# A change to a kernel

A Trainium2 kernel in Tile. Each change is traced through the code before it is run; then its result is given, and at the end why.

## The inputs

From the reference program:

~~~python
D_MODEL = 1024
BATCH = 1
SEQ = 1024
DEPTH = 1
N_META = 16
ATTN_WIDTH = D_MODEL // 2
SSM_WIDTH = D_MODEL - ATTN_WIDTH
N_ATTN_HEADS = 4
QK_DIM = ATTN_WIDTH // N_ATTN_HEADS // 2
V_DIM = 2 * QK_DIM
ROT_DIM = QK_DIM // 4
ROPE_THETA = 500000.0
SSM_GROUP = 16
N_SSM_GROUPS = SSM_WIDTH // SSM_GROUP
SSM_STATE = 64
D_FF = -(-8 * D_MODEL // (3 * 256)) * 256
Q_BLOCK = 128
EPS = 1e-6
QK_COLS = N_ATTN_HEADS * QK_DIM
V_COLS = N_ATTN_HEADS * V_DIM
IN_COLS = 4 * QK_COLS + V_COLS + SSM_WIDTH
_first_inputs = first_inputs
_narrow_inputs = first_inputs
D_PLE = 256
RET_HEAD_DIM = 128
RET_WIDTH = D_MODEL // 2
RET_HEADS = RET_WIDTH // RET_HEAD_DIM
RET_CHUNK = 128
RWKV_HEAD_DIM = 64
RWKV_WIDTH = D_MODEL - RET_WIDTH
RWKV_HEADS = RWKV_WIDTH // RWKV_HEAD_DIM
DECAY_LORA = 64
AAA_LORA = 64
GATE_LORA = 128
D_FF_2 = ((8 * D_MODEL + 3 * 256 - 1) // (3 * 256)) * 256
RET_COLS = 4 * RET_WIDTH
RWKV_COLS = 3 * RWKV_WIDTH + DECAY_LORA + AAA_LORA + GATE_LORA
def setup_inputs(seed=0):
    out = dict(first_inputs(seed))
    for name, value in second_inputs(seed + 1).items():
        if name != "x":
            out[name + "_2"] = value
    return out
def setup_inputs(seed=0):
    import zlib
    import numpy as np
    out = dict(_drawn_inputs(seed))
    spreads = {}
    factors = {}
    for name, (base, spread) in spreads.items():
        noise = np.random.default_rng([zlib.crc32(name.encode()), seed]).standard_normal(out[name].shape)
        drawn = base * np.exp(spread * noise) if base else spread * noise
        out[name] = __import__('jax').numpy.asarray(drawn.astype(out[name].dtype))
    for name, factor in factors.items():
        out[name] = (out[name] * factor).astype(out[name].dtype)
    return out
~~~

## The kernel

This version passes the check below. Parts that the changes do not touch are left out, as marked.

~~~python
import itertools
import math
from contextlib import ExitStack
import numpy as np
import concourse.bass as bass
import concourse.tile as tile
from concourse import mybir
F32 = mybir.dt.float32
F32R = mybir.dt.float32r
AF = mybir.ActivationFunctionType
ALU = mybir.AluOpType
AX = mybir.AxisListType
PSUM = bass.MemoryType.PSUM
DRAM = bass.MemoryType.DRAM
NT = 8
RS = [62] * 12 + [97] * 4
PJ = 14
OE = 24
NH = 14
CHN, SON, PRN, FIL = 22, 43, 26, 1.0
S5N, S5A = 300, 1000
GLN = 16
HC, HS, HP = 200, 200, 200
H5, HA, HW, HG = 0, 100, 0, 0
P1B, SCX, ATB = 1, 1, 2
STG = "st"
W2B = 1
QB, QTB, QKB, ATN = 14, 1, 1, 400
WK = 4, 2
WV = 4, 1
VKN, QLD, ATI = 350, 45, 20
SCB, TRB = 3, 1
QLP, AMA, OCE, CMP, CMT = 1, 1, 0, 3, 0
NEG = -float(2.0**100)
CDEC = math.exp(-0.5)
GAMMA = [1.0 - 2.0 ** (-5.0 - h) for h in range(4)]
class Builder:
    def __init__(self, tc, I, out):
        self.tc, self.nc, self.I, self.out = tc, tc.nc, I, out
        self.n = 0
        self.top = ExitStack()
        self.const = self.pool("const", 1)
        self.dram = self.top.enter_context(tc.tile_pool(name="dram", bufs=1, space=DRAM))
        self.S = {}
        for name, shape in SCRATCH:
            self.S[name] = self.t(self.dram, shape, tag=name)
        self.C = {}
    def pool(self, name, bufs=1, space=None, stack=None, side=None):
        kw = {"space": space} if space else {}
        if side:
            kw["side"] = side
        return (stack or self.top).enter_context(
            self.tc.tile_pool(name=name, bufs=bufs, reuse_waits="tile", **kw))
    def t(self, pool, shape, dt=F32, tag=None, bufs=None):
        self.n += 1
        kw = {"bufs": bufs} if bufs else {}
        return pool.tile(list(shape), dt, tag=tag, name=f"{tag}_{self.n}", **kw)
    def load_const(self, name, pool=None):
        src = self.I[name]
        c = self.t(pool or self.const, src.shape, tag="c_" + name)
        self.nc.sync.dma_start(c, src)
        if pool is None:
            self.C[name] = c
        return c
    def split(self, hi, lo, src, hi_eng=None):
        self.nc.scalar.activation(hi, src, AF.Copy)
        self.nc.vector.tensor_tensor(lo, src, hi, ALU.subtract)
    def wpool(self, name, units, raws, stack, side=None):
        pw = self.pool(name, units, None, stack, side)
        return pw, raws
    def wunit(self, src, ws=None):
        pw, raws = ws or self.ws
        with self.tc.high_priority(HW) if HW else ExitStack():
            raw = self.t(pw, [128, 1024], F32, "raw", raws)
            self.nc.sync.dma_start(raw, src)
            hi = self.t(pw, [128, 1024], F32R, "w")
            lo = self.t(pw, [128, 1024], F32R, "w")
            self.split(hi, lo, raw)
        return hi, lo
    def mm3(self, out, l, r, start, stop):
        mm = self.nc.tensor.matmul
        mm(out, l[0], r[0], start=start, stop=False)
        mm(out, l[0], r[1], start=False, stop=False)
        mm(out, l[1], r[0], start=False, stop=stop)
    def rsqrt(self, pool, ss, n, eps, rows=128, tag="rs"):
        nc = self.nc
        w = ss.shape[-1]
        ms = self.t(pool, [128, w], tag=tag + "m")
        r = self.t(pool, [128, w], tag=tag)
        nc.gpsimd.tensor_scalar(ms[:rows], ss[:rows], 1.0 / n, eps, ALU.mult, ALU.add)
        nc.gpsimd.tensor_tensor(r[:rows], ms[:rows], self.half[:rows, 0:w], ALU.pow)
        return r
    def norm_T(self, st, get_x, gain, hT, pstr, free=None, between=None):
        for grp in range(2):
            for _ in self.norm_half(grp, st, get_x, gain, [x[grp] for x in hT], pstr, "tr", free, grp and between):
                pass
    def norm_half(self, grp, st, get_x, gain, hT, pstr, tag, free=None, between=None):
# ... lines 98 to 121 left out
    def h_half(self):
        return [tuple(self.t(self.ph, [128, 512], F32R, "h") for _ in range(2)) for _ in range(8)]
    def new_hT(self):
        h = [self.h_half() for _ in range(2)]
        return [(h[0][k], h[1][k]) for k in range(8)]
    def ffn(self, hT, w, acc, fresh, pf, ps):
        nc = self.nc
        W, F = {}, {}
        def load(grp):
            for f in (2 * grp, 2 * grp + 1):
                W["up", f] = [self.wunit(w[f, j]) for j in range(2)]
        def up(f, n):
            pg = self.t(ps, [128, 512], tag="g", bufs=2)
            pu = self.t(ps, [128, 512], tag="u", bufs=2)
            for pp, ww in zip((pg, pu), W["up", f]):
                for k in range(8):
                    kc = slice(128 * k, 128 * k + 128)
                    self.mm3(pp, (ww[0][:, kc], ww[1][:, kc]), hT[k][n], k == 0, k == 7)
            s = self.t(pf, [128, 512], tag="s", bufs=2)
            nc.scalar.activation(s, pg, AF.Silu)
            v = self.t(pf, [128, 512], tag="v", bufs=2)
            nc.vector.tensor_tensor(v, s, pu, ALU.mult)
            fh = self.t(pf, [128, 512], F32R, "fh", 6)
            fl = self.t(pf, [128, 512], F32R, "fl", 6)
            self.split(fh, fl, v)
            F[f, n] = fh, fl
# ... lines 148 to 164 left out
        for grp in range(11):
            load(grp)
            f = 2 * grp
            if grp == 0:
                todo = [(up, f, 0), (up, f + 1, 0), (up, f, 1), (up, f + 1, 1)]
            elif grp < 10:
                todo = [(down, grp - 1, 0), (down, grp - 1, 1), (up, f, 0), (up, f, 1), (up, f + 1, 0), (up, f + 1, 1)]
            else:
                todo = [(down, 9, 0), (down, 9, 1), (up, f, 0), (up, f + 1, 0), (down, 10, 0), (up, f, 1), (up, f + 1, 1), (down, 10, 1)]
            for x in todo:
                x[0](*x[1:])
    def project_u(self, px, between):
        nc, C, I = self.nc, self.C, self.I
# ... lines 178 to 183 left out
        with ExitStack() as s2:
# ... lines 185 to 189 left out
            def u_mm(o, l, k):
                ww = w[k // 2]
                wc = slice(512 * (k % 2), 512 * (k % 2) + 512)
                self.mm3(o, l, (ww[0][:, wc], ww[1][:, wc]), k == 0, k == 7)
            for half in range(2):
                hc = slice(512 * half, 512 * half + 512)
                if half:
# ... lines 197 to 202 left out
                    gm = self.t(pp, [128, 8, 16], tag="gm")
                    nc.vector.tensor_tensor(gm, mraw, g[:, 0:8].unsqueeze(2).to_broadcast([128, 8, 16]), ALU.mult)
                    self.split(mh, ml, gm)
                    msq = self.t(pp, [128, 8, 16], tag="msq")
                    nc.scalar.activation(msq, mraw, AF.Square)
                    pu = [self.t(ps, [128, 512], tag="u", bufs=6) for t in range(4)]
                    pm = self.t(ps, [128, 512], tag="um")
                for k in range(8):
                    raw = self.t(pp, [128, 512], tag="xraw", bufs=3)
# ... lines 212 to 244 left out
                if half:
                    e = self.t(pp, [128, 512], tag="ue", bufs=2)
                    nc.scalar.activation(e[0:16], pm[0:16], AF.Copy, scale=self.mrs[0:16])
                    nc.sync.dma_start(self.S["um"], e[0:16])
                for t in range(4):
                    if half and t:
# ... lines 251 to 256 left out
    def xl(self, t, k):
        if t == 8:
            return self.mT[0][:, k], self.mT[1][:, k]
        hi, lo = self.xT[k][t // 4]
        c = slice(128 * (t % 4), 128 * (t % 4) + 128)
        return hi[:, c], lo[:, c]
    def xscale(self, t):
        return self.mrs[0:16] if t == 8 else self.xrs[t // 4][:, t % 4 : t % 4 + 1]
    def proj_tile(self, t, w, ps, out):
        rows = 16 if t == 8 else 128
        p = self.t(ps, [128, 512], tag="mm")[:, 0:256]
        for k in range(8):
            ww = w[k // 4]
            wc = slice(256 * (k % 4), 256 * (k % 4) + 256)
            self.mm3(p[0:rows], self.xl(t, k), (ww[0][:, wc], ww[1][:, wc]), k == 0, k == 7)
            yield
        out.append(p)
    def v_all(self, ps, pq):
        nc = self.nc
        for n in range(2):
            c = slice(256 * n, 256 * n + 256)
            vm = self.t(pq, [16, 256], tag="vm")
            w = [self.wunit(self.I["w_vqk"][n, j]) for j in range(2)]
            for t in list(range(NT)) + [8]:
                p = []
                yield from self.proj_tile(t, w, ps, p)
                nc.scalar.activation(vm if t == 8 else self.v[:, t, c], p[0][0:16] if t == 8 else p[0], AF.Copy, scale=self.xscale(t))
                yield
            nc.sync.dma_start(self.S["vm"][:, c], vm)
    def qk_tile(self, hp, q, t, w, ps, pq):
        nc = self.nc
        rows = 16 if t == 8 else 128
        p = []
        yield from self.proj_tile(t, w, ps, p)
        p = p[0]
        e = self.t(pq, [128, 4, 2, 64], tag="qk", bufs=2 if q else QKB)
        nc.scalar.activation(e[0:rows], p[0:rows].rearrange("p (g d) -> p g d", g=4).unsqueeze(2).to_broadcast([rows, 4, 2, 64]),
                             AF.Copy, scale=self.xscale(t))
        yield
        ev = e.rearrange("p g u d -> p (g u) d")[0:rows]
        x1, x2 = ev[:, :, 0:8], ev[:, :, 8:16]
        tab = self.C["rope"].rearrange("p (t s d) -> p t s d", t=9, s=2)[0:rows, t]
        cc = tab[:, 0].unsqueeze(1).to_broadcast([rows, 8, 8])
        ss = tab[:, 1].unsqueeze(1).to_broadcast([rows, 8, 8])
        m = [self.t(pq, [128, 8, 8], tag=f"rp{i}", bufs=1)[0:rows] for i in range(4)]
        for o, a, b in ((m[0], x1, cc), (m[1], x2, ss), (m[2], x2, cc), (m[3], x1, ss)):
# ... lines 303 to 316 left out
        else:
            c = slice(0, 16) if t == 8 else slice(16 + 128 * t, 144 + 128 * t)
            K = self.K[hp][:, :, c]
# ... lines 320 to 322 left out
    def qk_all(self, q, ps, pq):
        last = None
        for hp in range(2):
            w = [self.wunit(self.I["w_vqk"][2 + 2 * hp + 1 - q, j]) for j in range(2)]
            for t in ([] if q else [8]) + list(range(NT)):
                g = self.qk_tile(hp, q, t, w, ps, pq)
                yield from self.side(([(last, 1)] if last else []) + [(self.some(g, 10), 1)])
                last = g
        yield from last
    def score_bank(self, ps):
        self.nsc += 1
        more = self.sc_more and self.nsc % 3 == 0
        return self.t(self.sc_more if more else ps, [128, 512], tag="sc", bufs=2 if more else SCB)
    def attn_scores(self, hp, t, h, ps, pa, out):
# ... lines 337 to 343 left out
        nc.scalar.activation(qh, q, AF.Copy)
        (nc.gpsimd if QLP else nc.vector).tensor_tensor(ql, q, qh, ALU.subtract)
        yield
        P, R, S = [], [], []
# ... lines 348 to 391 left out
    def attn_values(self, i, hp, t, h, A, r0, ps, pa, st):
# ... lines 393 to 399 left out
        am = self.t(pa, [16, 128], tag="am", bufs=2)
        (nc.scalar.copy if AMA else nc.vector.tensor_copy)(am, pm[0:16, 0:128])
        yield
        vc = slice(128 * (2 * hp + h), 128 * (2 * hp + h) + 128)
# ... lines 404 to 422 left out
    def attn_close(self, hp, t, oc, ps, pa):
# ... lines 424 to 431 left out
        for h in range(2):
            (nc.gpsimd if OCE else nc.vector).tensor_scalar(oc[:, h], oc[:, h], rs[:, h : h + 1], 0.0, ALU.mult, ALU.add)
        yield
        pt = self.t(ps, [128, 4, 128], tag="tr", bufs=TRB)
# ... lines 436 to 442 left out
    def attn_all(self, ps, pa):
        order = [(hp, t, h) for hp in range(2) for t in range(NT) for h in range(2)]
        st = {}
        A = {}
        for i in range(len(order) + 4):
# ... lines 448 to 455 left out
            if i < len(order):
                A[i] = []
                hp, t, h = order[i]
                g.append((self.attn_scores(hp, t, h, ps, pa, A[i]), 9 + 4 * ((143 + 128 * t) // 512 + 1)))
            yield from self.side(g)
    def lam_consts(self):
        nc = self.nc
# ... lines 463 to 476 left out
    def phase_a(self):
        nc, I = self.nc, self.I
        A = ExitStack()
        X = ExitStack()
# ... lines 481 to 485 left out
        Z = {}
        with ExitStack() as sc:
            keep = self.pool("s5c", 1, None, sc, "right")
            with ExitStack() as s:
                self.ws = self.wpool("wA", 8, 2, s)
                tmp = self.pool("s5t", 1, None, s, "right")
                self.project_u(px, lambda: self.merge([(self.s5_params(keep, tmp, Z), 1)]))
                self.lam_consts()
            with ExitStack() as s:
# ... lines 495 to 513 left out
            self.ws = self.wpool("wQ", *WK, s)
            pq = self.pool("pq1", 1, stack=s)
            ps = self.pool("pqps1", 2, PSUM, s)
            qk = self.qk_all(1, ps, pq)
            self.merge([(self.some(qk, QLD), 1)])
            self.merge([(qk, 350), (self.upto(attn, ATI), ATN)])
        X.close()
        if SCX:
            self.sc_more = self.pool("scx", 1, PSUM, A)
        self.merge([(attn, 1)])
        A.close()
    def upto(self, gen, n):
        while self.attn_i < n and next(gen, 0) != 0:
            yield
    def cmul(self, eng, o, a, b, tmp, conj=False, eng2=None):
        t0, t1 = tmp[0:2]
        eng.tensor_tensor(t0, a[0], b[0], ALU.mult)
        eng.tensor_tensor(t1, a[1], b[1], ALU.mult)
        eng.tensor_tensor(o[0], t0, t1, ALU.add if conj else ALU.subtract)
        yield
        t0, t1 = tmp[-2:]
        (eng2 or eng).tensor_tensor(t0, a[0], b[1], ALU.mult)
        (eng2 or eng).tensor_tensor(t1, a[1], b[0], ALU.mult)
        eng.tensor_tensor(o[1], t1, t0, ALU.subtract if conj else ALU.add)
        yield
    def s5_params(self, keep, p, Z):
        nc = self.nc
        V = nc.vector
        TT = V.tensor_tensor
        prm = self.load_const("s5p", p)
        are, aim, ldt = (prm[:, 16 * i : 16 * i + 16] for i in range(3))
        N = iter(range(1000))
        def n(w=16):
            return self.t(p, [128, w], tag=f"sp{next(N)}")
        def cn(shape=(128, 16)):
            return tuple(self.t(p, shape, tag=f"sp{next(N)}") for _ in range(2))
        tmp = [self.t(p, [128, 128], tag=f"st{i}") for i in range(4)]
        def tm(shape):
            sz = int(np.prod(shape[1:]))
            out = []
            for x in tmp:
                v = x[:, 0:sz]
                if len(shape) == 3:
                    v = v.rearrange("p (a b) -> p a b", a=shape[1])
                out.append(v)
            return out
        def cm(o, a, b, shape=(128, 16), eng=None):
            yield from self.cmul(eng or V, o, a, b, tm(shape))
        dt = n(); mag = n(); ang = n(); k = n(); r = n(); ab = n()
        nc.scalar.activation(dt, ldt, AF.Exp)
# ... lines 564 to 576 left out
        E = {1: cn()}
# ... lines 578 to 582 left out
        yield
        pw = [self.t(keep, [128, 16, 9], tag=f"pw{i}") for i in range(2)]
        V.memset(pw[0][:, :, 0:1], 1.0)
        V.memset(pw[1][:, :, 0:1], 0.0)
        def P(a, b):
            return tuple(x[:, :, a:b] for x in pw)
        def bc(z, w):
            return tuple(x.unsqueeze(2).to_broadcast([128, 16, w]) if len(x.shape) == 2 else x.to_broadcast([128, 16, w]) for x in z)
        TT(pw[0][:, :, 1], mag, E[1][0], ALU.mult)
        TT(pw[1][:, :, 1], mag, E[1][1], ALU.mult)
        yield from cm(P(2, 3), P(1, 2), P(1, 2), (128, 16, 1))
        yield from cm(P(3, 5), P(1, 3), bc(P(2, 3), 2), (128, 16, 2))
        yield from cm(P(5, 9), P(1, 5), bc(P(4, 5), 4), (128, 16, 4))
        rv = [self.t(keep, [128, 16, 8], tag=f"rv{i}") for i in range(2)]
        for i in range(2):
            for j in range(8):
                V.tensor_copy(rv[i][:, :, j], pw[i][:, :, 7 - j])
        den, x1, nr = n(), n(), n()
        TT(den, are, are, ALU.mult)
        TT(x1, aim, aim, ALU.mult)
        TT(den, den, x1, ALU.add)
        V.reciprocal(den, den)
        V.tensor_scalar(nr, pw[0][:, :, 1], 1.0, None, ALU.subtract)
        f = tuple(self.t(keep, [128, 16], tag=f"f{i}") for i in range(2))
        yield from self.cmul(V, f, (nr, pw[1][:, :, 1]), (are, aim), tm((128, 16)), conj=True)
        for i in range(2):
            TT(f[i], f[i], den, ALU.mult)
# ... lines 610 to 612 left out
        TT(m8, m8, m8, ALU.mult)
        Z.update(pw=pw, rv=rv, m8=m8, f=bc(f, 16))
        yield
        G = nc.gpsimd
        for i in range(11):
            E[2 << i] = cn()
            yield from cm(E[2 << i], E[1 << i], E[1 << i])
        eb = [self.t(keep, [128, 16, 16], tag=f"eb{i}") for i in range(2)]
        ea = [self.t(keep, [128, 16, 9], tag=f"ea{i}") for i in range(2)]
        for tab, base, lv in ((eb, 8, 4), (ea, 128, 3)):
            G.memset(tab[0][:, :, 0:1], 1.0)
            G.memset(tab[1][:, :, 0:1], 0.0)
            for i in range(2):
                G.tensor_copy(tab[i][:, :, 1], E[base][i])
            for l in range(1, lv):
                w = 1 << l
                yield from cm(tuple(x[:, :, w : 2 * w] for x in tab), tuple(x[:, :, 0:w] for x in tab), bc(E[base << l], w), (128, 16, w), G)
        for i in range(2):
            G.tensor_copy(ea[i][:, :, 8], E[1024][i])
        Z.update(ea=ea, eb=eb)
    def s5_input(self, p, Z):
        V = self.nc.vector
        cs = self.t(p, [128, 2, 256], tag="cs")
        nc = self.nc
        bs = self.t(p, [128, 2, 256], tag="v")
        nc.sync.dma_start(bs, self.I["s5bc"][:, 0:2])
        nc.sync.dma_start(cs, self.I["s5bc"][:, 2:4])
        bre, bim, cre, cim = (x[:, i].rearrange("p (g h) -> p g h", g=16) for x in (bs, cs) for i in range(2))
        bb = [self.t(p, [128, 16, 16], tag=f"bb{i}") for i in range(2)]
        tmp = [self.t(p, [128, 576], tag=f"tg{i}")[:, 0:256].rearrange("p (a b) -> p a b", a=16) for i in range(2)]
        yield from self.cmul(V, bb, Z["f"], (bre, bim), tmp)
        ncim = self.t(p, [128, 16, 16], tag="ncim")
        V.tensor_scalar(ncim, cim, -1.0, 0.0, ALU.mult, ALU.add)
        Z.update(bb=bb, cre=cre, cim=cim, ncim=ncim)
    def s5_tables(self, q, Z, p, ps, D):
        nc = self.nc
        V, G, AC = nc.vector, nc.gpsimd, nc.scalar
        gs = slice(4 * q, 4 * q + 4)
        sh = [128, 4, 8, 16]
        tg = [self.t(p, [128, 576], tag=f"tg{i}") for i in range(2)]
        tv = [self.t(p, [128, 520], tag=f"td{i}")[:, 0:512].rearrange("p (g j h) -> p g j h", g=4, j=8) for i in range(2)]
        t8 = [x[:, 0:512].rearrange("p (g j h) -> p g j h", g=4, j=8) for x in tg]
        t9 = [x.rearrange("p (g j h) -> p g j h", g=4, j=9) for x in tg]
        w1 = [self.t(p, sh, tag=f"w1{i}") for i in range(2)]
        w3 = [self.t(p, sh, tag=f"w3{i}", bufs=2) for i in range(2)]
        def up(z, lo, hi):
            return tuple(x[:, gs, lo:hi].unsqueeze(3).to_broadcast(sh) for x in z)
        def hb(z):
            return tuple(x[:, gs].unsqueeze(2).to_broadcast(sh) for x in z)
        yield from self.cmul(V, w1, up(Z["rv"], 0, 8), hb(Z["bb"]), tv)
        w1f = [x.rearrange("p g j h -> p g (j h)") for x in w1]
        w1t = D["w1t"] = self.t(p, [128, 2, 4, 128], tag="w1t", bufs=W2B)
        for i in range(2):
            pt = self.t(ps, [128, 4, 128], tag=STG, bufs=1)
            for g in range(4):
                nc.tensor.transpose(pt[:, g], w1f[i][:, g], self.ident)
            AC.copy(w1t[:, i], pt)
            yield
        kt = self.t(p, [128, 8, 16], tag="kt")
        dm = self.t(p, [128, 8, 16], tag="dm")
        G.tensor_tensor(dm, Z["dsk"][:, 128 * q : 128 * q + 128].rearrange("p (g h) -> p g h", g=8),
                        Z["skipm"].unsqueeze(1).to_broadcast([128, 8, 16]), ALU.mult)
        yield
        for g2 in range(2):
            pk = self.t(ps, [128, 4, 16], tag=STG, bufs=1)
            b = slice(64 * g2, 64 * g2 + 64)
            for g in range(4):
                gg = 4 * q + g
                nc.tensor.matmul(pk[:, g], w1f[0][b, g], Z["cre"][b, gg], start=True, stop=False)
                nc.tensor.matmul(pk[:, g], w1f[1][b, g], Z["ncim"][b, gg], start=False, stop=True)
            V.tensor_tensor(kt[:, g2::2], pk, dm[:, g2::2], ALU.add)
            yield
        yield from self.cmul(G, w3, up(Z["pw"], 1, 9), hb((Z["cre"], Z["cim"])), t8)
        G.tensor_scalar(w3[1], w3[1], -1.0, 0.0, ALU.mult, ALU.add)
        D["w3f"] = [x.rearrange("p g j h -> p g (j h)") for x in w3]
        yield
        tb = [self.t(p, [128, 4, 9, 16], tag=f"tb{i}") for i in range(2)]
        s9 = [128, 4, 9, 16]
        yield from self.cmul(G, tb, tuple(x[:, gs].unsqueeze(3).to_broadcast(s9) for x in Z["ea"]),
                             tuple(x[:, gs].unsqueeze(2).to_broadcast(s9) for x in Z["eb"]), t9)
        D["T"] = tuple(x.rearrange("p g a b -> p g (a b)")[:, :, 0:130] for x in tb)
        w2 = D["w2"] = self.t(p, [128, 8, 8, 16], tag="w2", bufs=W2B)
        for half in range(2):
            pt = self.t(ps, [128, 4, 8, 16], tag=STG, bufs=1)
            for i in range(4):
                o = 16 * (7 - 4 * half - i)
                nc.tensor.matmul(pt[:, i], Z["shift"][:, o : o + 128], kt.rearrange("p g h -> p (g h)"), start=True, stop=True)
            AC.copy(w2[:, :, 4 * half : 4 * half + 4].rearrange("p g i h -> p i g h"), pt)
            yield
    def s5_main(self, q, Z, p, ps, D):
        nc = self.nc
        V, G, AC = nc.vector, nc.gpsimd, nc.scalar
        w1t, w2, w3f, T = (D[x] for x in ("w1t", "w2", "w3f", "T"))
        ub = self.t(p, [128, 8, 128], tag="io", bufs=2)
        nc.sync.dma_start(ub, self.S["u"].rearrange("(c j) e -> c j e", j=8)[:, :, 128 * q : 128 * q + 128])
        um = self.t(p, [2, 8, 128], tag="io", bufs=2)
        nc.sync.dma_start(um, self.S["um"].rearrange("(c j) e -> c j e", j=8)[:, :, 128 * q : 128 * q + 128])
        ur = ub.rearrange("c j (h g) -> c (j h) g", g=8)
        umr = um.rearrange("c j (h g) -> c (j h) g", g=8)
        u = self.t(p, [128, 8, 130], tag="u")
        for half in range(2):
            pt = self.t(ps, [128, 4, 128], tag="s")
            for g in range(4):
                nc.tensor.transpose(pt[:, g], ur[:, :, 4 * half + g], self.ident)
            AC.copy(u[:, 4 * half : 4 * half + 4, 2:130], pt)
            yield
        pt = self.t(ps, [128, 8, 2], tag="s")
        for g in range(8):
            nc.tensor.transpose(pt[:, g], umr[:, :, g], self.ident[0:2, 0:2])
        V.tensor_copy(u[:, :, 0:2], pt)
        yield
        v = self.t(p, [128, 2, 4, 130], tag="v")
        for g in range(4):
            pv = self.t(ps, [128, 2, 130], tag="s")
            for i in range(2):
                for g2 in range(2):
                    b = slice(64 * g2, 64 * g2 + 64)
                    nc.tensor.matmul(pv[b, i], w1t[:, i, g, b], u[:, 2 * g + g2], start=True, stop=True)
            AC.copy(v[:, :, g], pv)
            yield
        tv = [self.t(p, [128, 520], tag=f"td{i}").rearrange("p (g c) -> p g c", g=4) for i in range(4 if CMT else 2)]
        vr = self.t(p, [128, 2, 4, 130], tag="vr")
        yield from self.cmul(V, (vr[:, 0], vr[:, 1]), (v[:, 0], v[:, 1]), T, tv, conj=True, eng2=G if CMP & 1 else None)
        for i in range(2):
            for g in range(4):
                V.tensor_tensor_scan(v[:, i, g], Z["m8"][:, 4 * q + g : 4 * q + g + 1].to_broadcast([128, 130]), vr[:, i, g], 0.0, ALU.mult, ALU.add)
                yield
        yield from self.cmul(V, (vr[:, 0], vr[:, 1]), (v[:, 0], v[:, 1]), T, tv, eng2=G if CMP & 2 else None)
        ya = self.t(p, [128, 8, 8, 16], tag="io", bufs=2)
        for g2 in range(2):
            pt = self.t(ps, [128, 4, 8, 16], tag="s")
            b = slice(64 * g2, 64 * g2 + 64)
            for g in range(4):
                o = pt[:, g].rearrange("p i h -> p (i h)")
                nc.tensor.matmul(o, u[:, 2 * g + g2, 2:130], w2[:, 2 * g + g2].rearrange("p i h -> p (i h)"), start=True, stop=False)
                nc.tensor.matmul(o, vr[b, 0, g, 1:129], w3f[0][b, g], start=False, stop=False)
                nc.tensor.matmul(o, vr[b, 1, g, 1:129], w3f[1][b, g], start=False, stop=True)
            AC.copy(ya[:, :, g2::2].rearrange("p i g h -> p g i h"), pt)
            yield
        y = self.t(p, [128, 1024], tag="io", bufs=2)
        yv = y.rearrange("p (c i) -> p i c", i=8)
        for half in range(2):
            pt = self.t(ps, [128, 4, 128], tag="s")
            for i in range(4):
                nc.tensor.transpose(pt[:, i], ya[:, 4 * half + i].rearrange("p g h -> p (g h)"), self.ident)
            AC.copy(yv[:, 4 * half : 4 * half + 4], pt)
            yield
        nc.sync.dma_start(self.S["yT"][q], y)
    def s5_all(self, Z, p, ps):
        for c in ("dsk", "skipm", "shift"):
            Z[c] = self.load_const(c, p)
        yield from self.s5_input(p, Z)
        D = [{} for _ in range(4)]
        yield from self.s5_tables(0, Z, p, ps, D[0])
        for q in range(4):
            g = [(self.s5_main(q, Z, p, ps, D[q]), 73)]
            if q < 3:
                g.append((self.s5_tables(q + 1, Z, p, ps, D[q + 1]), 42))
            yield from self.side(g)
    def h_quad(self):
        return [tuple(self.t(self.ph, [128, 512], F32R, "h") for _ in range(2)) for _ in range(4)]
    def cat_quad(self, th, ct, p):
        for k in range(4):
            raw = self.t(p, [128, 512], tag="craw", bufs=2)
            self.nc.sync.dma_start(raw, self.S["cT"][k, :, 512 * th : 512 * th + 512])
            self.split(*ct[k], raw)
# ... lines 779 to 834 left out
        nc, I = self.nc, self.I
# ... lines 836 to 910 left out
    def proj_cols(self, w, hT, hf, ps):
        p = self.t(ps, [128, 512], tag="mm")
        for k in range(8):
            kc = slice(128 * k, 128 * k + 128)
            self.mm3(p, (w[0][:, kc], w[1][:, kc]), hT[k][hf], k == 0, k == 7)
        return p
    def shift(self, p, pool, i, hf, out):
        nc = self.nc
        t1 = self.t(pool, [128, 513], tag="t1", bufs=1)
        nc.scalar.activation(t1[:, 1:513], p, AF.Copy, scale=self.rwc[:, i : i + 1])
        if hf == 0:
            nc.gpsimd.memset(t1[:, 0:1], 0.0)
            nc.scalar.copy(self.carry[:, i : i + 1], t1[:, 512:513])
        else:
            nc.scalar.copy(t1[:, 0:1], self.carry[:, i : i + 1])
        nc.vector.scalar_tensor_tensor(out, p, self.omu[:, i : i + 1], t1[:, 0:512], ALU.mult, ALU.add)
    def phase_lora(self, hT, pc):
        nc, I = self.nc, self.I
        with ExitStack() as s:
# ... lines 930 to 939 left out
            for hf in range(2):
                c = slice(512 * hf, 512 * hf + 512)
                for i in range(2):
                    pp = self.proj_cols(w[i], hT, hf, ps)
                    x = self.t(p, [128, 512], tag="lx", bufs=2)
                    self.shift(pp, p, i, hf, x)
                    if i == 0:
                        nc.scalar.activation(x[0:64], x[0:64], AF.Tanh)
# ... lines 948 to 961 left out
    def rw_proj(self, pr, hT, pk, pt, ps):
        out = self.rkv[pr] = {}
        ws = {}
        for i, n in enumerate("rkv"):
            ws[n] = self.wunit(self.I["w_rw"][2 + 3 * pr + i])
            for hf in range(2):
                x = self.t(pk, [128, 512], tag=n)
                pp = self.t(ps, [128, 512], tag="mm", bufs=2)
                for k in range(8):
                    kc = slice(128 * k, 128 * k + 128)
                    self.mm3(pp, (ws[n][0][:, kc], ws[n][1][:, kc]), hT[k][hf], k == 0, k == 7)
                    yield
                self.shift(pp, pt, 2 + 3 * pr + i, hf, x)
                out[n, hf] = x
                yield
    def rw_pre(self, n, p, ps, B, D):
        nc = self.nc
        V, G, AC, TE = nc.vector, nc.gpsimd, nc.scalar, nc.tensor
# ... lines 980 to 984 left out
        def vec(n):
            return self.rwc[:, 14 + 4 * n + pr : 15 + 4 * n + pr]
        kkw, kaw, rkw = vec(2), vec(3), vec(4)
        def tmp(tag, bufs=1):
            return self.t(p, [128, 256], tag=tag, bufs=bufs)
        def ch(x):
            return x.rearrange("p (c t) -> p c t", c=4)
        a, s = tmp("a", 2), tmp("s", 2)
        for m, x in ((0, s), (1, a)):
            nc.sync.dma_start(x, self.S["lr"][m, pr, :, c0])
        cs, P, Pi = tmp("cs"), tmp("P"), tmp("Pi")
        V.tensor_tensor_scan(cs, B["reset"], s, 0.0, ALU.mult, ALU.add)
        yield
# ... lines 998 to 1002 left out
        yield
        u = tmp("u", 2)
        AC.activation(u, k, AF.Square, scale=kkw)
        pd = self.t(ps, [128, 256], tag="r0", bufs=2)
        TE.matmul(pd, self.C["bones"], u, start=True, stop=True)
        yield
        d = tmp("d")
        V.tensor_scalar(d, pd, 1e-24, None, ALU.max)
        V.reciprocal(d, d)
        yield
        AR = D["AR"] = self.t(p, [128, 4, 2, 64], tag="AR", bufs=3)
# ... lines 1014 to 1021 left out
        KB = self.t(p, [128, 4, 2, 64], tag="KB", bufs=2)
        V.scalar_tensor_tensor(d, k, kkw, a, ALU.mult, ALU.mult)
        yield
        for h in range(2):
            q = slice(64 * h, 64 * h + 64)
            V.tensor_tensor(KB[q, :, 1 - h], ch(d)[q], ch(Pi)[q], ALU.mult)
            yield
        u = tmp("u", 2)
        V.tensor_scalar(u, a, kaw, self.oka[:, pr : pr + 1], ALU.mult, ALU.add)
        yield
# ... lines 1032 to 1037 left out
        AA = D["AA"] = self.t(p, [128, 2, 4, 2, 64], tag="AA", bufs=3)
        for h in range(2):
# ... lines 1040 to 1044 left out
            yield
            V.tensor_tensor(AA[:, h], pa, B["mask"].unsqueeze(1).to_broadcast([128, 4, 2, 64]), ALU.mult)
            yield
        ds = self.t(self.dram, [4, 2, 4, 16, 16], tag="ds", bufs=2)
# ... lines 1049 to 1052 left out
        A = D["A"] = self.t(p, [128, 256], tag="As", bufs=2)
# ... lines 1054 to 1070 left out
        VU = D["VU"] = self.t(p, [128, 4, 2, 64], tag="VU", bufs=3)
# ... lines 1072 to 1081 left out
    def rw_solve(self, n, p, ps, B, D):
        nc = self.nc
        V, G, AC, TE = nc.vector, nc.gpsimd, nc.scalar, nc.tensor
        T = self.t(p, [128, 4, 16], tag="Tt", bufs=2)
# ... lines 1086 to 1098 left out
        H = [slice(0, 64), slice(64, 128)]
        s4 = [128, 4, 4, 16]
        def mat(tag):
            return self.t(p, [128, 4, 64], tag=tag)
        def v4(x):
            return x.rearrange("p c (b i) -> p c b i", b=4)
        def per(f):
            px = self.t(ps, [128, 4, 64], tag="r0", bufs=2)
            for c in range(4):
                for h in range(2):
                    f(px[H[h], c], h, c)
            return px
        bd, ob = (B["blk"][:, i].unsqueeze(1).unsqueeze(3).to_broadcast(s4) for i in range(2))
        M = mat("M")
# ... lines 1113 to 1121 left out
        E = mat("E")
        V.tensor_tensor(v4(E), v4(px), ob, ALU.mult)
        yield
        W = M
        for i in range(3):
            px = per(lambda o, h, c: TE.matmul(o, E[H[h], c], W[H[h], c], start=True, stop=True))
            yield
            W = self.t(p, [128, 4, 64], tag="TT", bufs=2) if i == 2 else mat(f"W{i}")
# ... lines 1130 to 1132 left out
    def rw_chain(self, n, p, ps, B, D):
        nc = self.nc
        V, G, AC, TE = nc.vector, nc.gpsimd, nc.scalar, nc.tensor
        pr, qt = n // 4, n % 4
        c0 = slice(256 * qt, 256 * qt + 256)
        H = [slice(0, 64), slice(64, 128)]
        AR, AA, KBt, TT, VU, pc = (D[x] for x in ("AR", "AA", "KBt", "TT", "VU", "pc"))
        lnw, lnb = (self.rwc[:, 14 + 4 * m + pr : 15 + 4 * m + pr] for m in (5, 6))
        def ch(x):
            return x.rearrange("p (c t) -> p c t", c=4)
        if qt == 0:
            self.rwS = None
        py = self.t(ps, [128, 4, 64], tag="ry", bufs=1)
        for c in range(4):
            S = self.rwS
# ... lines 1148 to 1152 left out
            X = self.t(p, [128, 64], tag="X", bufs=2)
# ... lines 1154 to 1207 left out
    def ret_proj(self, t, w, hT, ps, out):
        tk = slice(128 * (t % 4), 128 * (t % 4) + 128)
        pp = self.t(ps, [128, 512], tag="mm", bufs=2)[:, 0:256]
        for k in range(8):
            ww = w[k // 4]
            wc = slice(256 * (k % 4), 256 * (k % 4) + 256)
            self.mm3(pp, [x[:, tk] for x in hT[k][t // 4]], (ww[0][:, wc], ww[1][:, wc]), k == 0, k == 7)
            yield
        out.append(pp)
    def ret_qk(self, h, t, w, hT, p, ps, out):
        nc = self.nc
        pp = []
        yield from self.ret_proj(t, w, hT, ps, pp)
        e = self.t(p, [128, 2, 2, 64], tag="re", bufs=2)
        nc.scalar.activation(e[:, 0].rearrange("p a b -> p (a b)"), pp[0][:, 0:128], AF.Copy, scale=self.C2["rsc"][:, h : h + 1])
        nc.scalar.copy(e[:, 1].rearrange("p a b -> p (a b)"), pp[0][:, 128:256])
        out[t] = e
        yield
    def ret_tile(self, h, t, e, vg, mask, p, ps):
        nc = self.nc
        V, G, AC, TE = nc.vector, nc.gpsimd, nc.scalar, nc.tensor
        tk = slice(128 * t, 128 * t + 128)
        v, gt = vg[:, t, 0], vg[:, t, 1]
        tb = self.t(p, [128, 2, 64], tag="rtb", bufs=1)
# ... lines 1232 to 1252 left out
        st = self.t(p, [128, 128], tag="rs_t", bufs=1)
        V.tensor_tensor(st, pS, mask, ALU.mult)
        yield
        R = self.retR
# ... lines 1257 to 1270 left out
        TE.matmul(po, st, v, start=True, stop=t == 0)
# ... lines 1272 to 1286 left out
        py = self.t(ps, [128, 512], tag="rt", bufs=2)[:, 0:128]
# ... lines 1288 to 1290 left out
        AC.activation(o, py, AF.Copy, scale=self.C["gcol"][:, 41 + h : 42 + h])
# ... lines 1292 to 1294 left out
        nc, I = self.nc, self.I
# ... lines 1296 to 1315 left out
    def o_load(self, th, ct, ks, p):
        for k in ks:
            raw = self.t(p, [128, 512], tag="r")
            self.nc.sync.dma_start(raw, self.S["cT"][k, :, 512 * th : 512 * th + 512])
            self.split(*ct[k], raw)
            yield
    def o_half(self, th, ct, pw, raws, p, ps, tags, acc):
        nc = self.nc
        for nh in range(2):
# ... lines 1325 to 1341 left out
    def phase_mixers(self, hT):
        with ExitStack() as s:
# ... lines 1344 to 1346 left out
            B = {}
# ... lines 1348 to 1352 left out
            D = [{} for _ in range(16)]
            def step(i, *more):
                gens = []
                if 0 <= i - 2 < 16:
                    gens.append((self.ahead(self.rw_chain(i - 2, p, ps, B, D[i - 2]), HC), CHN))
                if 0 <= i - 1 < 16:
                    gens.append((self.ahead(self.rw_solve(i - 1, p, ps, B, D[i - 1]), HS), SON))
                if i < 16:
                    gens.append((self.ahead(self.rw_pre(i, p, ps, B, D[i]), HP), PRN))
                self.merge(gens + [(self.some(g, n), n * FIL) for g, n in more])
# ... lines 1363 to 1390 left out
    def acc_half(self, side=None):
        n = len(self.acc)
        p = self.pool(f"acc{n}", 1, None, None, side)
        self.acc += [self.t(p, [128, 1024], tag=f"acc{n + t}") for t in range(4)]
    def ahead(self, gen, n):
        while True:
            with self.tc.high_priority(n):
                if next(gen, 0) == 0:
                    return
            yield
    @staticmethod
    def some(gen, n):
        for _ in range(n):
            if next(gen, 0) == 0:
                return
            yield
    @staticmethod
    def side(gens):
        live = [[0.0, g, n] for g, n in gens]
        while live:
            x = min(live, key=lambda e: e[0])
            if next(x[1], 0) == 0:
                live.remove(x)
            x[0] += 1.0 / x[2]
            yield
    def merge(self, gens):
        for _ in self.side(gens):
            pass
    def embed_up(self, p, ps):
        nc, I = self.nc, self.I
# ... lines 1421 to 1432 left out
    def phase_o(self, ct, hT, pst):
        with ExitStack() as s:
            p = self.pool("op", 1, None, s)
            pw = self.pool("ow", 8, None, s)
            ps = self.pool("opps", 1, PSUM, s)
            self.merge([(self.o_load(1, ct, (7,), p), 1)])
            def norm(th):
                return self.norm_half(th, self.pn, lambda t: self.acc[t], self.C["gcol"][:, 24:32], [x[th] for x in hT], pst, "tr")
            self.merge([(self.o_half(1, ct, pw, [("raw", 5)], p, ps, [("o", 4)] * 4, self.acc[4:]), 72), (norm(0), NH)])
            self.merge([(norm(1), 1)])
    def phase_ffn2(self, hT, pst):
        nc, I = self.nc, self.I
# ... lines 1445 to 1479 left out
    def setup(self):
        nc = self.nc
        self.load_const("gcol")
        self.half = self.t(self.const, [128, 16], tag="half")
        nc.gpsimd.memset(self.half, -0.5)
        self.ones = self.t(self.const, [128, 1], tag="ones")
        nc.gpsimd.memset(self.ones, 1.0)
# ... lines 1487 to 1506 left out
SCRATCH = [("u", (1024, 512)), ("um", (16, 512)), ("vm", (16, 512)), ("yT", (4, 128, 1024)), ("h1", (8, 128, 1024)),
           ("h2", (8, 128, 1024)), ("cT", (8, 128, 1024)), ("pu", (8, 128, 1024)), ("lr", (3, 4, 128, 1024))]
def layout(inputs):
    f = {k: np.asarray(v) for k, v in inputs.items()}
    A = np.ascontiguousarray
    d = {}
    def cols(v, n):
        return v.reshape(n, 128).T
# ... lines 1515 to 1535 left out
    def nhalf(w):
        r = w.reshape(4, 2, 128, 2, 512).transpose(3, 0, 2, 1, 4)
        return A(r.reshape(2, 4, 128, 1024))
# ... lines 1539 to 1545 left out
    tiles = [range(1536, 1664), range(1664, 1792)]
# ... lines 1547 to 1564 left out
    def gp(v):
        return v.reshape(16, 2, 64, -1).transpose(1, 2, 0, 3).reshape(128, -1)
# ... lines 1567 to 1575 left out
def tables():
    F = np.float32
    t = {}
    I = np.eye(128, dtype=F)
# ... lines 1580 to 1614 left out
def kernel(**inputs):
# ... lines 1616 to 1620 left out
    for name, a in arrays.items():
        args[name] = nc.dram_tensor(name, a.shape, mybir.dt.from_np(a.dtype), kind="ExternalInput").ap()
    out = nc.dram_tensor("out", (1024, 1024), F32, kind="ExternalOutput").ap()
# ... lines 1624 to 1628 left out
~~~

## The check

Each version is built for the chip and then run in the instruction-level simulator with its race detector on. The run must end, and the outputs must be finite and agree with the reference within bounds. A version can fail by a data race, a semaphore race, a deadlock, NaN or inf, wrong values, a read of memory that it has not written, or a refusal by the build. The simulator fills memory that was never written with NaN and refuses most reads of bytes that still belong to an earlier tile. Tile gives a tile its slot at its first write; tiles of one tag take their slots in the order in which the code first writes them, while other ready work may be reordered; a deadlock over slots is found when the kernel is built.

## Change 1, to the kernel above

~~~diff
--- before.py
+++ after.py
@@ -30,7 +30,7 @@
 WV = 4, 1
 VKN, QLD, ATI = 350, 45, 20
 SCB, TRB = 3, 1
-QLP, AMA, OCE, CMP, CMT = 1, 1, 0, 3, 0
+QLP, AMA, OCE, CMP, CMT = 1, 1, 0, 0, 0
 NEG = -float(2.0**100)
 CDEC = math.exp(-0.5)
 GAMMA = [1.0 - 2.0 ** (-5.0 - h) for h in range(4)]
@@ -526,12 +526,12 @@
         while self.attn_i < n and next(gen, 0) != 0:
             yield
     def cmul(self, eng, o, a, b, tmp, conj=False, eng2=None):
-        t0, t1 = tmp[0:2]
+        t0, t1 = tmp() if callable(tmp) else tmp[0:2]
         eng.tensor_tensor(t0, a[0], b[0], ALU.mult)
         eng.tensor_tensor(t1, a[1], b[1], ALU.mult)
         eng.tensor_tensor(o[0], t0, t1, ALU.add if conj else ALU.subtract)
         yield
-        t0, t1 = tmp[-2:]
+        t0, t1 = tmp() if callable(tmp) else tmp[-2:]
         (eng2 or eng).tensor_tensor(t0, a[0], b[1], ALU.mult)
         (eng2 or eng).tensor_tensor(t1, a[1], b[0], ALU.mult)
         eng.tensor_tensor(o[1], t1, t0, ALU.subtract if conj else ALU.add)
@@ -639,7 +639,7 @@
         nc.sync.dma_start(cs, self.I["s5bc"][:, 2:4])
         bre, bim, cre, cim = (x[:, i].rearrange("p (g h) -> p g h", g=16) for x in (bs, cs) for i in range(2))
         bb = [self.t(p, [128, 16, 16], tag=f"bb{i}") for i in range(2)]
-        tmp = [self.t(p, [128, 576], tag=f"tg{i}")[:, 0:256].rearrange("p (a b) -> p a b", a=16) for i in range(2)]
+        tmp = [self.t(p, [128, 576], tag=f"td{i}")[:, 0:256].rearrange("p (a b) -> p a b", a=16) for i in range(2)]
         yield from self.cmul(V, bb, Z["f"], (bre, bim), tmp)
         ncim = self.t(p, [128, 16, 16], tag="ncim")
         V.tensor_scalar(ncim, cim, -1.0, 0.0, ALU.mult, ALU.add)
@@ -649,17 +649,17 @@
         V, G, AC = nc.vector, nc.gpsimd, nc.scalar
         gs = slice(4 * q, 4 * q + 4)
         sh = [128, 4, 8, 16]
-        tg = [self.t(p, [128, 576], tag=f"tg{i}") for i in range(2)]
-        tv = [self.t(p, [128, 520], tag=f"td{i}")[:, 0:512].rearrange("p (g j h) -> p g j h", g=4, j=8) for i in range(2)]
-        t8 = [x[:, 0:512].rearrange("p (g j h) -> p g j h", g=4, j=8) for x in tg]
-        t9 = [x.rearrange("p (g j h) -> p g j h", g=4, j=9) for x in tg]
+        def t8():
+            return [self.t(p, [128, 576], tag=f"td{i}")[:, 0:512].rearrange("p (g j h) -> p g j h", g=4, j=8) for i in range(2)]
+        def t9():
+            return [self.t(p, [128, 576], tag=f"td{i}").rearrange("p (g j h) -> p g j h", g=4, j=9) for i in range(2)]
         w1 = [self.t(p, sh, tag=f"w1{i}") for i in range(2)]
         w3 = [self.t(p, sh, tag=f"w3{i}", bufs=2) for i in range(2)]
         def up(z, lo, hi):
             return tuple(x[:, gs, lo:hi].unsqueeze(3).to_broadcast(sh) for x in z)
         def hb(z):
             return tuple(x[:, gs].unsqueeze(2).to_broadcast(sh) for x in z)
-        yield from self.cmul(V, w1, up(Z["rv"], 0, 8), hb(Z["bb"]), tv)
+        yield from self.cmul(V, w1, up(Z["rv"], 0, 8), hb(Z["bb"]), t8)
         w1f = [x.rearrange("p g j h -> p g (j h)") for x in w1]
         w1t = D["w1t"] = self.t(p, [128, 2, 4, 128], tag="w1t", bufs=W2B)
         for i in range(2):
@@ -682,13 +682,13 @@
                 nc.tensor.matmul(pk[:, g], w1f[1][b, g], Z["ncim"][b, gg], start=False, stop=True)
             V.tensor_tensor(kt[:, g2::2], pk, dm[:, g2::2], ALU.add)
             yield
-        yield from self.cmul(G, w3, up(Z["pw"], 1, 9), hb((Z["cre"], Z["cim"])), t8)
-        G.tensor_scalar(w3[1], w3[1], -1.0, 0.0, ALU.mult, ALU.add)
+        yield from self.cmul(V, w3, up(Z["pw"], 1, 9), hb((Z["cre"], Z["cim"])), t8)
+        V.tensor_scalar(w3[1], w3[1], -1.0, 0.0, ALU.mult, ALU.add)
         D["w3f"] = [x.rearrange("p g j h -> p g (j h)") for x in w3]
         yield
         tb = [self.t(p, [128, 4, 9, 16], tag=f"tb{i}") for i in range(2)]
         s9 = [128, 4, 9, 16]
-        yield from self.cmul(G, tb, tuple(x[:, gs].unsqueeze(3).to_broadcast(s9) for x in Z["ea"]),
+        yield from self.cmul(V, tb, tuple(x[:, gs].unsqueeze(3).to_broadcast(s9) for x in Z["ea"]),
                              tuple(x[:, gs].unsqueeze(2).to_broadcast(s9) for x in Z["eb"]), t9)
         D["T"] = tuple(x.rearrange("p g a b -> p g (a b)")[:, :, 0:130] for x in tb)
         w2 = D["w2"] = self.t(p, [128, 8, 8, 16], tag="w2", bufs=W2B)
@@ -705,11 +705,11 @@
         w1t, w2, w3f, T = (D[x] for x in ("w1t", "w2", "w3f", "T"))
         ub = self.t(p, [128, 8, 128], tag="io", bufs=2)
         nc.sync.dma_start(ub, self.S["u"].rearrange("(c j) e -> c j e", j=8)[:, :, 128 * q : 128 * q + 128])
-        um = self.t(p, [2, 8, 128], tag="io", bufs=2)
+        um = self.t(p, [2, 8, 128], tag="v")
         nc.sync.dma_start(um, self.S["um"].rearrange("(c j) e -> c j e", j=8)[:, :, 128 * q : 128 * q + 128])
         ur = ub.rearrange("c j (h g) -> c (j h) g", g=8)
         umr = um.rearrange("c j (h g) -> c (j h) g", g=8)
-        u = self.t(p, [128, 8, 130], tag="u")
+        u = self.t(p, [128, 8, 130], tag="u", bufs=2)
         for half in range(2):
             pt = self.t(ps, [128, 4, 128], tag="s")
             for g in range(4):
@@ -730,7 +730,8 @@
                     nc.tensor.matmul(pv[b, i], w1t[:, i, g, b], u[:, 2 * g + g2], start=True, stop=True)
             AC.copy(v[:, :, g], pv)
             yield
-        tv = [self.t(p, [128, 520], tag=f"td{i}").rearrange("p (g c) -> p g c", g=4) for i in range(4 if CMT else 2)]
+        def tv():
+            return [self.t(p, [128, 576], tag=f"td{i}")[:, 0:520].rearrange("p (g c) -> p g c", g=4) for i in range(2)]
         vr = self.t(p, [128, 2, 4, 130], tag="vr")
         yield from self.cmul(V, (vr[:, 0], vr[:, 1]), (v[:, 0], v[:, 1]), T, tv, conj=True, eng2=G if CMP & 1 else None)
         for i in range(2):
~~~

### Trace

1. Hunks in order.
- `CMP` 3→0: `eng2` in both `s5_main` cmuls becomes `None`, so the cross products move from GpSimd to VectorE.
- `cmul`: a callable `tmp` gives a fresh pair of tiles for each half.
- `s5_input`: scratch tag `tg{i}`→`td{i}`, [128,576].
- `s5_tables`: `tg` and `tv` removed; `t8`, `t9` make fresh `td0`, `td1` tiles [128,576]; the `w1` cmul uses `t8`.
- The `w3` cmul, its negation and the `tb` cmul move from G to V.
- `um` moves from tag `io` (2 slots) to tag `v`; `u` gets `bufs=2`.
- `tv` in `s5_main` becomes a function: `td{i}` [128,576], columns 0:520.
The creation of pool `p` is in the left-out lines of `phase_a`, so its default `bufs` is unseen; one slot is taken as the hard case.

2. `cmul` by hand. First half: `t0` (td0, tile A0) is written by `tensor_tensor(t0, a[0], b[0])`, `t1` (td1, A1) by the next line, and both are read by the line writing `o[0]`. Then `yield`. Second half: fresh B0, B1, written, then read into `o[1]`. Does a tile stay live across a `yield`, where `side` switches generator? No: creation, both writes and the only read sit between two yields. Every `td` tile is written in full over the view that is then read.

3. Slot order on `td0`, `td1` with `s5_main(q)` and `s5_tables(q+1)` interleaved. Each tile's first write waits for the reader of the previous tile of the tag, which is written earlier in the code. Could that earlier reader depend on something behind it? The sharpest case is the `tb` cmul, `tb{i}` having no `bufs`: `o[0]` writes `tb0(q+1)`, which needs the slot of `tb0(q)`, read as `T` by both cmuls of `s5_main(q)`. If the `tb(q+1)` half came before main's last `T` read in code order, its `td` tiles would wait on `tb0(q)`, whose reader waits for `td`: a cycle that the old separate `tg` tag excluded. The order has to be counted.

4. Yields of `s5_main`, one `next` each: 1–2 transposes of `ur`; 3 `umr`; 4–7 `v` groups; 8–9 first cmul; 10–17 scans; 18–19 second cmul; 20–21 `ya`; 22–23 `y`; 24 final DMA. `next` number k runs at key (k−1)/73. The second cmul's halves run at 17/73 = 0.2329 and 18/73 = 0.2466.
Yields of `s5_tables`: 1–2 `w1` cmul; 3–4 `w1t`; 5 `dm`; 6–7 `pk`; 8–9 `w3` cmul; 10 negation; 11–12 `tb` cmul; 13–14 `w2`; 15 end. Key (k−1)/42. The `tb` halves run at 10/42 = 0.2381 and 11/42 = 0.2619.
The weights 73 and 42 exceed the counts 24 and 15; only their ratio enters `side`, so they set the pace and nothing else.

5. Merged code order around that point, identical for q = 0, 1, 2:
- 0.2329 main 18: td pair A, reads `T[0]`, `T[1]`, writes `vr[:,0]`.
- 0.2381 tables 11: td pair B; `t0 = ea0·eb0`, `t1 = ea1·eb1`; `tensor_tensor(o[0], t0, t1)` is the first write of `tb0(q+1)`.
- 0.2466 main 19: td pair C; `tensor_tensor(t0, a[0], b[1])` reads `tb1(q)`; `tensor_tensor(t1, a[1], b[0])` reads `tb0(q)`.
- 0.2619 tables 12: writes `tb1(q+1)`.
So a reader of `tb0(q)` stands after the first write of `tb0(q+1)`.

6. Dependencies with one slot per tag. The write of `tb0(q+1)` needs `tb0(q)` released. That release needs main 19's `t1` write, the first write of C1 on `td1`. Tiles of one tag are first written in code order, so C1 follows B1 and needs B1's slot. B1 is released only after its reader, which is the write of `tb0(q+1)`. The chain closes: `tb0(q+1)` write → release of `tb0(q)` → write of C1 → release of B1 → `tb0(q+1)` write. In the passing version the scratch of the tables' `tb` cmul was `tg`, and main's `tv` tiles were the same two tiles through both cmuls, already holding slots, so main 19 could run and free `tb0(q)`. With a default of two slots the cycle would vanish, since `tb0(q+1)` would have its own. The printed lines point to one: `w3` asks `bufs=2` on this pool and the diff raises `u` to `bufs=2`, both pointless at a default of 2. The cycle first appears at q = 0 with `s5_tables(1)`.

7. The other shared-`td` steps. Tables 1 (key 0, after main 1) and 2 write `w10`, `w11(q+1)`; the slots' earlier readers are the transposes and `pk` matmuls of `s5_tables(q)`, all earlier in code. Tables 8–9 (0.167, 0.190) write `w3(q+1)`: two slots, the old occupant `w3(q−1)` last read in `s5_main(q−1)`. Main 8–9 (0.096, 0.110) write `vr(q)`, whose predecessor's last readers are the `ya` matmuls of q−1. None of these waits on later code.

8. Tag `v`, sequence `bs`, `um0`, `v0`, `um1`, … `um3`, `v3`. `um0` waits for the `bb` cmul's reads of `bs`; `cs` has its own tag. `v(q)` waits for the eight `umr` transposes at main 3, which need only `um` and a PSUM `s` tile. `um(q+1)` waits for main 19 of q. `um` is 4096 bytes per partition, inside the 4160-byte slot of `v`; its DMA fills all of [2,8,128] before the transposes read it. Tag `io` now carries `ub`, `ya`, `y` on two slots with one user fewer. This part is acyclic apart from sitting behind step 6.

9. Shapes and operands. `t8` 4·8·16 = 512, `t9` 4·9·16 = 576, `tv` 4·130 = 520, all within 576. The operands moved to VectorE are fp32 SBUF tiles starting at partition 0. The Trainium skill, "VectorE: DVE Perf Modes", warns of a hang when two SBUF inputs start in different quadrants; here both start in quadrant 0. The arithmetic is unchanged. In `s5_input` the list `tmp` is reused for both halves, on one engine, tracked per tile.

10. Space per partition: `tg0`, `tg1` leave, −4608 bytes; `td` grows 2·(2304−2080) = +448; the second `u` slot adds 4160. Net 0, so no refusal for space is expected.

11. Weighing. No unwritten read, illegal operand or changed value was found. The one fault is the slot cycle of step 6 among `tb0`, `td1` and main's last cmul half. It follows from code order fixed by the keys 0.2381 < 0.2466, not from timing, so it holds on every schedule if `p` gives one slot per tag. Such a cycle is found when the kernel is built, ahead of any simulated fault. The forecast is a deadlock over slots; the remaining doubt is the unseen default `bufs` of `p`.

Verdict before the run: it deadlocks (chance of passing: 9 in 100).

### Result

The version deadlocked.

~~~text
DeadlockException: Deadlock detected!
Tile v_293_1353 (needed by I-1354, InstDMACopy from kernel.py::709) is waiting for a slot of tag 'v' of pool 's5' (bufs=1); all of that tag's slots are held by v_247_1067.
Tile dm_382_1823 (needed by I-1824, InstTensorTensor from kernel.py::673) is waiting for a slot of tag 'dm' of pool 's5' (bufs=1); all of that tag's slots are held by dm_316_1466.
Tile s_284_1284 (needed by I-1285, InstMatmult from kernel.py::748) is waiting for a slot of tag 's' of pool 's5ps' (bufs=1); all of that tag's slots are held by s_280_1258.
Tile w2_285_1304 (needed by I-1310, InstTensorCopy from kernel.py::700) is waiting for a slot of tag 'w2' of pool 's5' (bufs=1); all of that tag's slots are held by w2_229_990.
Tile st_290_1333 (needed by I-1334, InstMatmult from kernel.py::699) is waiting for a slot of tag 'st' of pool 's5ps' (bufs=1); all of that tag's slots are held by st_286_1305.
Tile td0_277_1251 (needed by I-1253, InstTensorTensor from kernel.py::535) is waiting for a slot of tag 'td0' of pool 's5' (bufs=1); all of that tag's slots are held by td0_275_1243.
Tile td1_278_1252 (needed by I-1254, InstTensorTensor from kernel.py::536) is waiting for a slot of tag 'td1' of pool 's5' (bufs=1); all of that tag's slots are held by td1_276_1244.
Tile tb0_273_1241 (needed by I-1247, InstTensorTensor from kernel.py::532) is waiting for a slot of tag 'tb0' of pool 's5' (bufs=1); all of that tag's slots are held by tb0_223_972.
Tile mm_605_3130 (needed by I-3131, InstMatmult from kernel.py::82) is waiting for a slot of tag 'mm' of pool 'pqps1' (bufs=2); all of that tag's slots are held by mm_591_3049, mm_597_3086.
Tile w_835_3836 (needed by I-3838, InstActivation from kernel.py::66) is waiting for a slot of tag 'w' of pool 'wQ' (bufs=4); all of that tag's slots are held by w_586_3039, w_587_3040, w_589_3045, w_590_3046.
If the tiles on a line above must be live at the same time, raise bufs= for their tag or give some of them another tag.
[cut]
~~~

## Trying a fix

Step 6 found it: tb0_273_1241 (line 532) waits for tb0_223_972, whose reader awaits td1_278_1252 (line 536), held by td1_276_1244; td0_277_1251 waits likewise. Ordering the tb cmul after main 19 breaks this without another slot. The message is cut.

~~~diff
--- before.py
+++ after.py
@@ -769,5 +769,5 @@
             g = [(self.s5_main(q, Z, p, ps, D[q]), 73)]
             if q < 3:
-                g.append((self.s5_tables(q + 1, Z, p, ps, D[q + 1]), 42))
+                g.append((self.s5_tables(q + 1, Z, p, ps, D[q + 1]), 40))
             yield from self.side(g)
     def h_quad(self):
~~~

Tables 11 moves to 10/40 = 0.25, behind main 19 at 18/73 = 0.2466, so every read of the old tb tiles precedes their successors. Tables 13 at 0.30 stays behind the last w2 read at 0.274. The forward wait of w1t needs only main 4 to 7, which use no td tile. No space is added. The remaining risk is the narrow order, or a fault in left-out lines that the deadlock hid. Chance of passing: 87 in 100.

The patched version passed the check.

The pass confirms that writing the `tb` tiles after main 19 breaks the cycle with one slot kept; the patched version was not run on a chip. It cures the fault and keeps the whole change. The cost is a tie between correctness and pace: 0.25 lies just behind 0.2466, so a changed weight or yield count can bring the deadlock back. A second slot on ``tag=f"tb{i}"`` would remove that tie for 4608 bytes.

## Why change 1 failed

The rules are Tile's: a tile takes its slot at its first write, the slot frees after its last reader, and tiles of one tag are first written in code order. Before the change the `tb` cmul used `tg` scratch, and main's `tv` pair kept its slots through both cmuls. The last read of `T` therefore never waited on the next `tb` write, though `tb` had one slot then too.

On a chip. The build stops while the instructions are being ordered, so no program exists and nothing reaches a chip.

The trace in hindsight. Steps 4 to 6 decided it by merging the yields into code order.

Step 4's "they set the pace and nothing else" is false in effect: the ratio of the weights also fixes the order of first writes, and changing 42 to 40 turned the deadlock into a pass.

Step 2 holds for a callable `tmp`, the case it works through. The list `tmp` of `s5_input`, which step 9 names, is kept across one `yield`, with no other printed `td` user between its halves.

Steps 1 and 6 assumed one slot for the unseen pool `p`; the message settles it as bufs=1. The change's allocations, whose net step 10 put at zero, stayed in the patched version, and it was not refused for space.

To carry over. When interleaved generators are made to share a one-slot scratch tag, merge their yields into code order. For each output written from that scratch, check whether the tile holding the output's slot has a later reader that needs the same scratch tag, itself or through something it waits for. The weights of the merge are part of that check, since they fix the order.
